# A change to a kernel

A Trainium2 kernel in raw Bass. Each change is traced through the code before it is run; then its result is given, and at the end why.

## The inputs

From the reference program:

~~~python
D_MODEL = 1024
BATCH = 1
SEQ = 256
DEPTH = 2
ROPE_THETA = 500000.0
NORM_EPS = 1e-6
QBLOCK = 128
N_BRANCH = 3
MLA_HEADS = 8
MLA_NOPE = 64
MLA_ROPE = 32
MLA_V = 64
MLA_Q_RANK = 384
MLA_KV_RANK = 256
HEAD_DIM = 64
PARTIAL_ROT_DIM = HEAD_DIM // 4
DIL_CONFIGS = ((128, 1), (512, 4), (2048, 16))
DIL_GROUPS = len(DIL_CONFIGS)
DIL_HEADS = 6
DIFF_HEADS = 4
D_FF = 2816
CONV_WIDTH = 3
GATE_COLS = N_BRANCH * D_MODEL
MLA_COLS = MLA_Q_RANK + MLA_KV_RANK + MLA_ROPE
DIL_COLS = DIL_GROUPS * 3 * DIL_HEADS * HEAD_DIM
DIFF_COLS = 3 * DIFF_HEADS * 2 * HEAD_DIM
IN_COLS = GATE_COLS + MLA_COLS + DIL_COLS + DIFF_COLS
SPLITS = [GATE_COLS, GATE_COLS + MLA_COLS, GATE_COLS + MLA_COLS + DIL_COLS]
MLA_OUT = MLA_HEADS * MLA_V
DIL_OUT = DIL_HEADS * HEAD_DIM
DIFF_OUT = DIFF_HEADS * 2 * HEAD_DIM
kernel_name = 'hybrid_mla_dilated_diff_encoder'
_drawn_inputs = setup_inputs
def setup_inputs(seed: int = 0) -> dict:
    key = jax.random.key(seed)
    ks = jax.random.split(key, 24)
    f32 = jnp.float32
    def nrm(k, shape, scale):
        return jax.random.normal(k, shape, f32) * scale
    def gain(k, n):
        return 1.0 + 0.02 * jax.random.normal(k, (DEPTH, n), f32)
    x = jax.random.normal(ks[0], (BATCH, SEQ, D_MODEL), f32)
    positions = jnp.arange(SEQ, dtype=jnp.int32)[None, :] + jax.random.randint(ks[1], (BATCH, 1), 0, 1024, dtype=jnp.int32)
    return {
        'x': x,
        'positions': positions,
        'attn_pre_norm': gain(ks[2], D_MODEL),
        'w_in': nrm(ks[3], (DEPTH, D_MODEL, IN_COLS), D_MODEL ** -0.5),
        'mla_q_norm': gain(ks[4], MLA_Q_RANK),
        'mla_w_uq': nrm(ks[5], (DEPTH, MLA_Q_RANK, MLA_HEADS * (MLA_NOPE + MLA_ROPE)), MLA_Q_RANK ** -0.5),
        'mla_kv_norm': gain(ks[6], MLA_KV_RANK),
        'mla_w_ukv': nrm(ks[7], (DEPTH, MLA_KV_RANK, MLA_HEADS * (MLA_NOPE + MLA_V)), MLA_KV_RANK ** -0.5),
        'diff_lambda': nrm(ks[8], (DEPTH, 4, HEAD_DIM), 0.1),
        'diff_subln': gain(ks[9], 2 * HEAD_DIM),
        'w_branch_mla': nrm(ks[10], (DEPTH, MLA_OUT, D_MODEL), MLA_OUT ** -0.5),
        'w_branch_dil': nrm(ks[11], (DEPTH, DIL_OUT, D_MODEL), DIL_OUT ** -0.5),
        'w_branch_diff': nrm(ks[12], (DEPTH, DIFF_OUT, D_MODEL), DIFF_OUT ** -0.5),
        'w_out': nrm(ks[13], (DEPTH, D_MODEL, D_MODEL), D_MODEL ** -0.5),
        'attn_post_norm': gain(ks[14], D_MODEL),
        'ffn_pre_norm': gain(ks[15], D_MODEL),
        'w_up': nrm(ks[16], (DEPTH, D_MODEL, 2 * D_FF), D_MODEL ** -0.5),
        'ffn_conv': nrm(ks[17], (DEPTH, CONV_WIDTH, 2 * D_FF), CONV_WIDTH ** -0.5),
        'w_down': nrm(ks[18], (DEPTH, D_FF, D_MODEL), D_FF ** -0.5),
        'ffn_post_norm': gain(ks[19], D_MODEL),
    }
def setup_inputs(seed=0):
    import zlib
    import numpy as np
    out = dict(_drawn_inputs(seed))
    spreads = {}
    factors = {'mla_q_norm': 8.0,
     'mla_kv_norm': 8.0,
     'ffn_post_norm': 3.623,
     'diff_lambda': 3.863,
     'diff_subln': 8.0}
    for name, (base, spread) in spreads.items():
        noise = np.random.default_rng([zlib.crc32(name.encode()), seed]).standard_normal(out[name].shape)
        drawn = base * np.exp(spread * noise) if base else spread * noise
        out[name] = __import__('jax').numpy.asarray(drawn.astype(out[name].dtype))
    for name, factor in factors.items():
        out[name] = (out[name] * factor).astype(out[name].dtype)
    return out
~~~

## The kernel

This version passes the check below. Parts that the changes do not touch are left out, as marked.

~~~python
from contextlib import ExitStack
import math
import numpy as np
import concourse.bass as bass
from concourse import mybir
F32 = mybir.dt.float32
F32R = mybir.dt.float32r
BF16 = mybir.dt.bfloat16
I32 = mybir.dt.int32
ALU = mybir.AluOpType
ACT = mybir.ActivationFunctionType
AX = mybir.AxisListType
P = 128
D = 1024
SEQ = 256
DEPTH = 2
NT = SEQ // P
KD = D // P
# ... lines 19 to 25 left out
D_FF = 2816
# ... lines 27 to 29 left out
DIFF0 = DIL0 + DIL_G * 3 * DIL_H * HD
MLA_SCALE = float(QK_M) ** -0.5
SCALE = float(HD) ** -0.5
MASKED = -(2.0 ** 100)
NB = 4
# ... lines 35 to 46 stand in the diff
    for c in range(2):
        pieces += [("mla", c, k, 4, 336) for k in (0, 4)]
    pieces += [("diff", 0, k, 4, 512) for k in (0, 4)]
    pieces += [("diff", 1, 0, 4, 512), ("uq", 0, 0, 3, 384), ("diff", 1, 4, 4, 512), ("uq", 1, 0, 3, 384)]
    pieces += [("diff", 2, 0, 4, 512), ("ukv", 0, 0, 2, 512), ("diff", 2, 4, 4, 512), ("ukv", 1, 0, 2, 512)]
# ... lines 52 to 66 left out
PIECES = plan_pieces()
NPIECE = len(PIECES)
OUT0 = PIECES.index(("out", 0, 0, 4, 512))
UP0 = PIECES.index(("up", 0, 0, 8, 256))
# ... lines 71 to 74 left out
    kind, c, k0, nk, _ = PIECES[n]
    if kind in ("uq", "ukv") or (k0 + nk == 8 and ((kind == "diff" and c < 2) or (kind == "dil" and c % 3 < 2))):
# ... lines 77 to 153 left out
def plan_tiles():
    tiles, first = [], {}
    for n, (kind, c, k0, nk, cols) in enumerate(PIECES):
# ... lines 157 to 162 left out
        order = [(h, t) for t in range(NT) for h in range(halves)] if kind == "down" else [(h, t) for h in range(halves) for t in range(NT)]
# ... lines 164 to 178 left out
    kind, c = TILES[m][0:2]
# ... lines 180 to 183 left out
def emptied(n):
# ... lines 185 to 188 left out
    return who, sum(1 for m in DONE_ORDER[:DONE_ORDER.index(n) + 1] if (TILES[m][0] in BY_DVE) == (who == "dve"))
def emptied_by_dve(m):
    return sum(1 for x in DONE_ORDER[:DONE_ORDER.index(m) + 1] if TILES[x][0] in BY_DVE)
# ... lines 192 to 197 left out
SRING = 4
TURN_BANKS = {"attn": [(0, 2), (2, 2), (4, 2), (6, 2)], "merged": [(0, 2), (2, 2), (4, 2), (6, 2)],
              "latent": [(0, 2), (2, 2), (4, 1)]}
TURN_BEFORE = {"attn": 0, "latent": 8, "merged": 11, "ffn": 15}
TURN_STEP = {"attn": 2, "latent": 1, "merged": 1, "ffn": 1}
# ... lines 203 to 209 stand in the diff
    out, rest = [], 2 * math.pi
    for _ in range(3):
        e = math.floor(math.log2(rest))
        q = 2.0 ** (e - 7)
        c = math.floor(rest / q) * q
# ... lines 215 to 219 left out
def build_trunk(nc, a, out):
    with ExitStack() as ctx:
        def sb(name, shape, dt=F32, scope=ctx):
            return scope.enter_context(nc.sbuf_tensor(name, shape, dt))
        def sem(name):
            return ctx.enter_context(nc.semaphore(name))
        sb("pad_512", [P, 96])
        x = sb("x_rows", [P, NT, D])
        hT_hi = sb("hT_hi", [P, KD, SEQ], F32R)
        hT_lo = sb("hT_lo", [P, KD, SEQ], F32R)
# ... lines 230 to 233 left out
        ident = sb("ident", [P, P])
# ... lines 235 to 246 left out
        roots = sb("roots", [P, 6])
# ... lines 248 to 264 left out
        with ExitStack() as two:
# ... lines 266 to 272 left out
            xn = sb("x_normed", [P, NT, D], scope=two)
# ... lines 274 to 286 left out
            ang = sb("ang", [P, NT, 16], scope=five)
            turns = sb("turns", [P, NT, 16], scope=five)
            inv_freq = sb("inv_freq", [P, 16], scope=five)
        with ExitStack() as four:
            conv = sb("conv_out", [P, 2, 2, 512], scope=four)
# ... lines 292 to 297 stand in the diff
        bank = [ctx.enter_context(nc.psum_tensor(f"bank{i}", [P, 512], F32)) for i in range(8)]
        S_BANK, O_BANK = (bank[4], bank[5]), bank[7]
        def t_bank(n):
            return bank[6 + n % 2] if n < N_EARLY else bank[6]
        def dil_place(i):
# ... lines 303 to 316 left out
        raw_landed = [sem(f"raw_landed{i}") for i in range(RING)]
        hi_done, lo_done, piece_used = sem("hi_done"), sem("lo_done"), sem("piece_used")
        tile_full, tile_emptied_act, tile_emptied_dve = sem("tile_full"), sem("tile_emptied_act"), sem("tile_emptied_dve")
        roped = sem("roped")
        turn_full, turn_hi, turn_emptied = sem("turn_full"), sem("turn_hi"), sem("turn_emptied")
        t_full, t_emptied = sem("t_full"), sem("t_emptied")
        score_full, max_done, exp_done, probs_ready = sem("score_full"), sem("max_done"), sem("exp_done"), sem("probs_ready")
# ... lines 324 to 330 stand in the diff
        roots_ready = sem("roots_ready")
        merged_ready = sem("merged_ready")
        post_squares, x_ready = sem("post_squares"), sem("x_ready")
        conv_mid, conv_done = sem("conv_mid"), sem("conv_done")
        gelu_done, g_ready, g_hi_done, g_lo_done = sem("gelu_done"), sem("g_ready"), sem("g_hi_done"), sem("g_lo_done")
        gain_landed = sem("gain_landed")
        x_landed = sem("x_landed")
        positions_landed, parameters_landed, par_turned = sem("positions_landed"), sem("parameters_landed"), sem("par_turned")
        attn_gain_landed = sem("attn_gain_landed")
        lambda_landed = sem("lambda_landed")
        ident_ready, distance_ready, class_ready, masks_ready = sem("ident_ready"), sem("distance_ready"), sem("class_ready"), sem("masks_ready")
        angles, tables, lam_sums, lam_exps = sem("angles"), sem("tables"), sem("lam_sums"), sem("lam_exps")
        seeded = sem("seeded")
        par_ready, out_landed = sem("par_ready"), sem("out_landed")
        slot_claimed, key_claimed = sem("slot_claimed"), sem("key_claimed")
# ... lines 346 to 350 left out
        def weight_source(l, kind, c, k0, nk, cols):
            if kind in ("mla", "diff", "dil", "gate"):
                c0 = {"mla": MLA0 + 336 * c, "diff": DIFF0 + 512 * c, "dil": DIL0 + 384 * c, "gate": 512 * c}[kind]
                src = a["w_in"]
            elif kind == "uq":
                src, c0 = a["mla_w_uq"], 384 * c
            elif kind == "ukv":
                src, c0 = a["mla_w_ukv"], 512 * c
            elif kind in ("bmla", "bdil", "bdiff"):
                src, c0 = a["w_branch_" + kind[1:]], 0
            elif kind == "out":
                src, c0 = a["w_out"], 512 * c
            elif kind == "up":
                src, c0 = a["w_up"], (c % 2) * D_FF + 256 * (c // 2)
            else:
                src, c0, k0 = a["w_down"], 0, 2 * c
# ... lines 367 to 375 left out
        def own_order2(cols):
            return cols.rearrange("p (c j r) -> p c r j", c=2, r=4)
        def by_class2(cols):
            return cols.rearrange("p (c r j) -> p c r j", c=2, r=4)
        def class_rows(dram):
            view = dram[0].rearrange("(j r) d -> r j d", r=4)
            return [(slice(64 * (r % 2), 64 * (r % 2) + 64), r // 2, view[r]) for r in range(4)]
        def wait_tile(eng, l, m):
            if m in GROUP_END:
                eng.wait_ge(piece_used, l * NPIECE + (RING + GROUP_END[m] + 1))
# ... lines 386 to 392 stand in the diff
            return bank[((4, 5, 6, 7), (2, 3, 4, 5))[t][k // 2]][:, (k % 2) * P:(k % 2 + 1) * P]
        def store_rows(eng, r_odd):
            for t in range(NT):
                for h in range(2):
                    s = slice(h * 512, h * 512 + 512)
                    part, t_of, dst = class_rows(out)[2 * t + r_odd]
                    eng.wait_ge(x_ready, X_START + 8 * DEPTH - 4 + 2 * t + h + 1)
# ... lines 400 to 402 left out
        def _(sp):
# ... lines 404 to 406 left out
            for l in range(DEPTH):
                for n, piece in enumerate(PIECES):
                    if l or n >= RING:
                        sp.wait_ge(lo_done, l * NPIECE + (n + 1))
# ... lines 411 to 416 left out
                    sp.dma_start(cut(raw, n), weight_source(l, *piece)).then_inc(raw_landed[n % RING], 16)
# ... lines 418 to 420 left out
        def _(pool):
# ... lines 422 to 463 left out
            def root(l, key, squared, count, first):
# ... lines 465 to 471 left out
                nc.gpsimd.tensor_tensor(roots[:, j:j + 1], mean_squares[:, j:j + 1], minus_half[:], ALU.pow).then_inc(roots_ready, 1)
            for l in range(DEPTH):
# ... lines 474 to 476 left out
                nc.gpsimd.tensor_tensor(half_rstd, rstd_attn, half[:].broadcast_to([P, 2]), ALU.mult).then_inc(rstd_done, 1)
# ... lines 478 to 485 left out
                for n in DONE_ORDER:
                    kind, c, _, t = TILES[n]
                    if kind == "mla" and c == 1:
# ... lines 489 to 491 left out
                        if t == NT - 1:
                            pool.drain()
                            pool.wait_ge(latent_means, l + 1)
                            nc.gpsimd.tensor_tensor(inverse_roots[:, 0:4], mean_eps[:, 0:4], minus_half[:].broadcast_to([P, 4]), ALU.pow).then_inc(latent_roots, 1)
# ... lines 496 to 518 left out
        def _(act):
# ... lines 520 to 533 left out
            def split_hi(l, n):
                nk, cols = PIECES[n][3:5]
                act.wait_ge(raw_landed[n % RING], (l * (NPIECE // RING) + (n // RING + 1)) * 16)
                act.wait_ge(piece_used, l * NPIECE + (n + 1))
                nc.scalar.activation(w_hi[:, n % RING, 0:nk * cols], raw[:, n % RING, 0:nk * cols], ACT.Copy).then_inc(hi_done, 1)
            def empty_tile(l, n):
# ... lines 540 to 543 left out
                src = bank[n % NB]
# ... lines 545 to 569 left out
            def empty_t(l, key):
# ... lines 571 to 589 left out
                elif what == "tp":
# ... lines 591 to 593 left out
                    else:
                        pair, qt, part = dil_place(i)
# ... lines 596 to 600 left out
                    if 8 <= i < 16:
                        nc.scalar.activation(probsT[:, slot, 0:2, :].rearrange("p k (t q) -> p t k q", t=2),
                                             T_BANK[:].rearrange("p (t k q) -> p t k q", t=2, k=2), ACT.Copy).then_inc(t_emptied, 1)
                    else:
                        nc.scalar.activation(probsT[:, slot, :, qt * P:qt * P + P], T_BANK[:].rearrange("p (b q) -> p b q", b=4),
                                             ACT.Copy).then_inc(t_emptied, 1)
                else:
                    nc.scalar.activation(diff_o[:, i, :], T_BANK[:], ACT.Copy, scale=par_all[:, l, G_SUB:G_SUB + 1]).then_inc(t_emptied, 1)
                    act.wait_ge(t_emptied, BASE + l * NTB + (n + 1))
                    nc.scalar.activation(diff_oT[:, 0, :, i * P:i * P + P], diff_o[:, i, :].rearrange("p (h q) -> p h q", h=4),
                                         ACT.Copy).then_inc(diff_hi, 1)
            def empty_turn(l, what):
# ... lines 613 to 616 left out
                for b, (k0, nk) in enumerate(TURN_BANKS[what]):
# ... lines 618 to 622 left out
                    act.wait_ge(turn_full, l * NTURN + m)
                    src = bank[4 + b]
# ... lines 625 to 633 left out
            def ffn_hi(l, t, pairs):
                for pair in pairs:
                    act.wait_ge(turn_full, l * NTURN + (TURN_BEFORE["ffn"] + FFN_FULL.index((t, pair)) + 1))
                    for k in (2 * pair, 2 * pair + 1):
                        last = nc.scalar.activation(tile_tokens(hT_hi[:, k, :], t), turned_bank(t, k).rearrange("p (h j) -> p j h", h=2), ACT.Copy,
                                                    scale=par_all[:, l, PRE_F + k:PRE_F + k + 1])
                    last.then_inc(turn_hi, 1)
            def begin_hi(l, t, pairs):
                for pair in pairs:
                    act.wait_ge(turn_full, l * NTURN + (4 * t + pair + 1))
                    for k in (2 * pair, 2 * pair + 1):
# ... lines 645 to 650 stand in the diff
                for t in range(NT):
                    last = nc.scalar.activation(xn[:, t, :], x[:, t, :], ACT.Square, scale=1.0 / 32, accum_out=ss[:, 2 * t:2 * t + 1])
                last.then_inc(squares, 1)
            def post_square(l, which, t, h):
                wait_tile(act, l, post_tile(which, t, h))
                nc.scalar.activation(xn[:, t, h * 512:h * 512 + 512], bank[post_tile(which, t, h) % NB][:], ACT.Square, scale=1.0 / 32,
                                     accum_out=ss[:, 4 + 2 * t + h:5 + 2 * t + h]).then_inc(post_squares, 1)
            def pre_square(l, t):
                for h in range(2):
                    act.wait_ge(x_ready, l * 8 + (X_START + 2 * t + h + 1))
                    last = nc.scalar.activation(xn[:, t, h * 512:h * 512 + 512], x[:, t, h * 512:h * 512 + 512], ACT.Square, scale=1.0 / 32,
                                                accum_out=ss[:, 2 * t + h:2 * t + h + 1])
                    last.then_inc(ffn_squares, 1)
            for l in range(DEPTH):
                for step in STEPS:
                    what = step[0]
                    if what == "pre":
                        if l:
                            split_hi(l, 2)
# ... lines 670 to 674 left out
                        if l == 0:
                            lambda_exps()
                    elif what == "turn" and (l == 0 or step[1] != "attn"):
                        empty_turn(l, step[1])
                    elif what == "mid":
# ... lines 680 to 691 stand in the diff
                            split_hi(l + 1, 1)
                        for t in range(NT):
                            for h in range(2):
                                post_square(l, 1, t, h)
                        if l + 1 < DEPTH:
                            begin_hi(l + 1, 0, range(4))
                            begin_hi(l + 1, 1, range(4))
                    elif what == "latent":
                        for t in range(NT):
                            act.wait_ge(tile_emptied_act, l * N_ACT + 4)
                            nc.scalar.activation(xn[:, t, 0:Q_RANK], mla_seq[:, t, 0:Q_RANK], ACT.Square,
                                                 accum_out=ss[:, 2 * t:2 * t + 1])
                            nc.scalar.activation(xn[:, t, 512:512 + KV_RANK], mla_seq[:, t, Q_RANK:Q_RANK + KV_RANK], ACT.Square,
# ... lines 705 to 725 left out
                    elif what == "pv":
                        g = step[1]
                        if g < 4 or g >= 8:
                            act.wait_ge(o_full, l * NPV + (g + 1))
                            if g < 4:
                                nc.scalar.activation(mla_oT[:, g, 0, :], O_BANK[:, 0:SEQ], ACT.Copy).then_inc(o_hi, 1)
                            else:
                                nc.scalar.activation(dil_oT[:, g - 8, 0, :], O_BANK[:, 0:SEQ], ACT.Copy).then_inc(o_hi, 1)
                    elif what == "w":
                        n = step[1]
                        kind, c, k0, nk, cols = PIECES[n]
                        if n + 2 < NPIECE and n != UP0 - 1 and (l == 0 or n):
                            split_hi(l, n + 2)
                        if kind == "out" and c == 0 and k0 == 4:
                            for t in range(NT):
# ... lines 741 to 762 stand in the diff
                                empty_tile(l, m)
            store_rows(act, 1)
        @block.vector
        def _(dve):
            V = nc.vector
            V.sem_inc(lo_done, RING)
            for started in (tile_emptied_dve, conv_done, o_emptied):
                V.sem_inc(started, BASE)
            V.sem_inc(x_ready, X_START)
# ... lines 772 to 776 left out
            V.tensor_copy(par_all[:, :, PRE_A:PRE_A + 8], bank[0][:, 0:16].rearrange("p (l c) -> p l c", l=DEPTH)).then_inc(par_ready, 1)
            dve.drain()
            def rope_angles():
# ... lines 780 to 803 left out
                V.tensor_scalar(turns[:], turns[:], math.pi / 2, None, ALU.add).then_inc(angles, 1)
            def other_classes():
# ... lines 806 to 810 left out
                V.tensor_scalar(other_class, other_class, 0.0, MASKED, ALU.is_gt, ALU.mult).then_inc(class_ready, 1)
# ... lines 812 to 818 left out
            def lambda_sums():
# ... lines 820 to 822 left out
                V.tensor_reduce(lam_sum[:], lam_prod[:], AX.X, ALU.add).then_inc(lam_sums, 1)
# ... lines 824 to 829 left out
            def split_lo(l, n):
                nk, cols = PIECES[n][3:5]
                s = slice(0, nk * cols)
                dve.wait_ge(hi_done, l * NPIECE + (n + 1))
                V.tensor_tensor(w_lo[:, n % RING, s], raw[:, n % RING, s], w_hi[:, n % RING, s].bitcast(F32), ALU.subtract).then_inc(lo_done, 1)
            def empty_turn(l, what):
                for b, (k0, nk) in enumerate(TURN_BANKS[what]):
# ... lines 837 to 841 left out
                    dve.wait_ge(turn_hi, l * NTURN + m)
                    src = bank[4 + b]
                    if what == "merged":
                        last = V.scalar_tensor_tensor(out=hT_lo[:, k0:k0 + 2, :], in0=src[:].rearrange("p (k q) -> p k q", k=2), scalar=0.5,
                                                      in1=hT_hi[:, k0:k0 + 2, :].bitcast(F32), op0=ALU.mult, op1=ALU.subtract)
                    else:
                        hi, lo = (latT_hi, latT_lo) if what == "latent" else (hT_hi, hT_lo)
                        g0 = {"attn": PRE_A, "latent": G_Q}[what]
                        for k in range(nk):
                            last = V.scalar_tensor_tensor(out=lo[:, k0 + k, :], in0=src[:, k * SEQ:(k + 1) * SEQ],
                                                          scalar=par_all[:, l, g0 + k0 + k:g0 + k0 + k + 1],
                                                          in1=hi[:, k0 + k, :].bitcast(F32), op0=ALU.mult, op1=ALU.subtract)
                    last.then_inc(turn_emptied, TURN_STEP[what])
            def ffn_lo(l, t, pair):
                dve.wait_ge(turn_hi, l * NTURN + (TURN_BEFORE["ffn"] + FFN_HI.index((t, pair)) + 1))
                for k in (2 * pair, 2 * pair + 1):
                    last = V.scalar_tensor_tensor(out=tile_tokens(hT_lo[:, k, :], t), in0=turned_bank(t, k).rearrange("p (h j) -> p j h", h=2),
# ... lines 859 to 870 stand in the diff
                    for k in (2 * pair, 2 * pair + 1):
                        cols = slice(t * P, (t + 1) * P)
                        last = V.scalar_tensor_tensor(out=hT_lo[:, k, cols], in0=begun_bank(t, k), scalar=par_all[:, l, PRE_A + k:PRE_A + k + 1],
                                                      in1=hT_hi[:, k, cols].bitcast(F32), op0=ALU.mult, op1=ALU.subtract)
                    last.then_inc(turn_emptied, 1)
            def negmax_of(l, p):
# ... lines 877 to 881 left out
                for i in (2 * p, 2 * p + 1):
# ... lines 883 to 887 left out
                    else:
                        qt = dil_place(i)[1]
                        V.tensor_tensor_reduce(out=probs[:, b, :], in0=S_BANK[b][:], in1=mask[:, qt, :], scale=-1.0, scalar=3.0e38,
                                               op0=ALU.add, op1=ALU.min, accum_out=negmax[:, 2 * b:2 * b + 1]).then_inc(max_done, 1)
# ... lines 892 to 915 left out
            def empty_o(l, g):
                if g < 4:
                    dve.wait_ge(o_hi, l * 7 + (g + 1))
                    V.tensor_tensor(mla_oT[:, g, 1, :], O_BANK[:, 0:SEQ], mla_oT[:, g, 0, :].bitcast(F32), ALU.subtract).then_inc(o_emptied, 1)
# ... lines 920 to 923 left out
                else:
                    pair = g - 8
                    dve.wait_ge(o_hi, l * 7 + (5 + pair))
                    V.tensor_tensor(dil_oT[:, pair, 1, :], O_BANK[:, 0:SEQ], dil_oT[:, pair, 0, :].bitcast(F32), ALU.subtract).then_inc(o_emptied, 1)
# ... lines 928 to 935 left out
                if g == 7:
                    dve.drain()
                    V.tensor_scalar(mean_eps[:, 0:8], ss[:, 0:8], 1.0 / P, EPS, ALU.mult, ALU.add).then_inc(head_means, 1)
            def normalise_heads(l):
                dve.wait_ge(head_roots, l + 1)
                for t in range(NT):
                    rows = diff_o[:, t, :].rearrange("p (h d) -> p h d", h=4)
                    V.tensor_tensor(rows, rows, inverse_roots[:, 4 * t:4 * t + 4].rearrange("p (h o) -> p h o", o=1).broadcast_to([P, 4, P]),
                                    ALU.mult).then_inc(diff_rows, 1)
            def pre_attn(l):
                dve.wait_ge(squares, l + 1)
                V.tensor_scalar(mean_eps[:, 0:2], ss[:, 0:4:2], EPS, None, ALU.add).then_inc(attn_means, 1)
            def post_gained(l, which, t, h):
# ... lines 949 to 951 left out
                V.tensor_tensor(post_scratch(which, t)[:, s], bank[m % NB][:], post_gain[:, s], ALU.mult).then_inc(tile_emptied_dve, 1)
            def post_scratch(which, t):
                return square_ffn[:] if which else merged[:, t, :]
            def post_add(l, which, t):
# ... lines 956 to 958 left out
                for h in range(2):
                    s = slice(h * 512, h * 512 + 512)
                    V.scalar_tensor_tensor(out=x[:, t, s], in0=post_scratch(which, t)[:, s], scalar=roots[:, j:j + 1], in1=x[:, t, s],
                                           op0=ALU.mult, op1=ALU.add).then_inc(x_ready, 1)
            def empty_branch(l, n):
                kind = PIECES[n][0]
                f = first_of(n)
                for m in range(f, f + 4):
# ... lines 967 to 970 left out
                    if kind == "bmla":
                        V.scalar_tensor_tensor(out=merged[:, t, s], in0=gates[:, t, g0:g0 + 512], scalar=1.0, in1=bank[m % NB][:],
                                               op0=ALU.add, op1=ALU.mult).then_inc(tile_emptied_dve, 1)
                    else:
                        gs = gates[:, t, g0:g0 + 512]
                        V.scalar_tensor_tensor(out=gs, in0=gs, scalar=1.0, in1=bank[m % NB][:],
                                               op0=ALU.add, op1=ALU.mult).then_inc(tile_emptied_dve, 1)
# ... lines 978 to 981 left out
            for l in range(DEPTH):
                for step in STEPS:
# ... lines 984 to 997 left out
                        empty_turn(l, step[1])
                        if step[1] == "merged":
                            split_lo(l, OUT0 + 1)
                    elif what == "mid":
# ... lines 1002 to 1014 stand in the diff
                            split_lo(l + 1, 1)
                        for t in range(NT):
                            dve.drain()
                            if t == 0:
# ... lines 1019 to 1046 left out
                    elif what == "td":
                        t = step[1]
                        dve.wait_ge(diff_hi, l * 2 + (t + 1))
                        V.tensor_tensor(diff_oT[:, 1, :, t * P:t * P + P], diff_o[:, t, :].rearrange("p (h q) -> p h q", h=4),
                                        diff_oT[:, 0, :, t * P:t * P + P].bitcast(F32), ALU.subtract).then_inc(diff_lo, 1)
                    elif what == "w":
                        n = step[1]
                        kind, c, k0, nk, cols = PIECES[n]
                        if n + 2 < NPIECE and n not in (OUT0 - 1, UP0 - 1) and (l == 0 or n):
                            split_lo(l, n + 2)
                        if kind in ("bmla", "bdiff", "bdil") and k0 + nk == K_TOTAL[kind]:
                            empty_branch(l, n)
                        elif kind == "out" and c == 0 and k0 == 4:
                            dve.wait_ge(gain_landed, (l * 2 + 1) * 16)
                            for t in range(NT):
# ... lines 1062 to 1072 stand in the diff
                            for j in range(2):
                                ch = 22 * b + 2 * u + j
                                o = j * SEQ
# ... lines 1076 to 1088 stand in the diff
            pe.sem_inc(piece_used, RING)
            pe.wait_ge(ident_ready, 1)
            def keep_clock(steps, into):
                for _ in range(steps):
                    PE.transpose(into, ident[:], ident[:])
            keep_clock(WARM_UP, bank[7][:, 0:P])
            pe.wait_ge(attn_gain_landed, 16)
            for l in range(DEPTH):
                last = PE.transpose(bank[0][:, 8 * l:8 * l + 8], par_rows[0:8, 3 * DEPTH + l, :], ident[0:8, 0:8])
            last.then_inc(par_turned, 1)
            keep_clock(WARM_UP_LOAD, bank[7][:, 0:P])
# ... lines 1100 to 1107 left out
            def passes(dst, lhs, rhs_hi, rhs_lo, start, stop):
                PE.matmul(dst, lhs[1], rhs_hi, start=start, stop=False)
                PE.matmul(dst, lhs[0], rhs_lo, start=False, stop=False)
                return PE.matmul(dst, lhs[0], rhs_hi, start=False, stop=stop)
# ... lines 1112 to 1128 left out
            def wait_turned(l, kind, c, k):
# ... lines 1130 to 1133 left out
                pe.wait_ge(turn_emptied, l * NTURN + (TURN_BEFORE[what] + TURN_STEP[what] * (kk // 2 + 1)))
            def use_first(n):
                hi, lo = cut(w_hi, n), cut(w_lo, n)
                k0, cols = PIECES[n][2], PIECES[n][4]
                left = [(k0 + k, t) for k in range(4) for t in range(NT)]
                if n == 0:
# ... lines 1140 to 1145 left out
                    pe.wait_ge(lo_done, 1 + RING)
# ... lines 1147 to 1149 left out
                else:
                    pe.wait_ge(lo_done, n + 1 + RING)
# ... lines 1152 to 1156 left out
                last.then_inc(piece_used, 1)
            def use_piece(l, n):
# ... lines 1159 to 1162 left out
                kind, c, k0, nk, cols = PIECES[n]
                if n in JOINED:
                    return
                parts = [n - 1, n] if n - 1 in JOINED else [n]
                hi, lo = cut(w_hi, n), cut(w_lo, n)
                pe.wait_ge(lo_done, l * NPIECE + (n + 1 + RING))
# ... lines 1169 to 1183 stand in the diff
                width = cols // halves
                if kind == "down":
                    f = NTILE - 4
                    pe.wait_ge(g_lo_done, l * NU + (c + 1))
                    start, stop = c == 0, c == NU - 1
                else:
                    f = first_of(n)
                    start, stop = PIECES[parts[0]][2] == 0, k0 + nk == K_TOTAL[kind]
                if kind == "bmla" or kind == "bdil":
                    pe.wait_ge(o_emptied, BASE + l * NPV + (4 if kind == "bmla" else NPV))
                if kind == "bdiff":
                    pe.wait_ge(diff_lo, l * 2 + 2)
                for m in range(f, f + NT * halves):
                    h, t = TILES[m][2:4]
                    if start:
                        if m >= NB:
# ... lines 1200 to 1202 left out
                            else:
                                pe.wait_ge(tile_emptied_dve, BASE + l * N_DVE + count)
                        else:
                            pe.wait_ge(tile_emptied_dve, BASE + l * N_DVE + 0)
                    for part in parts:
                        hi, lo = cut(w_hi, part), cut(w_lo, part)
# ... lines 1209 to 1216 left out
                        if m == f + NT * halves - 1:
                            last.then_inc(piece_used, 1)
                    if stop and m not in GROUP_END:
                        last.then_inc(tile_full, 1)
            def begin(l):
                pe.wait_ge(conv_done, BASE + l * 2 * NU)
                def turn_x(t):
                    for k in range(KD):
                        if k % 4 == 0:
                            pe.wait_ge(x_ready, l * 8 + (2 * t + k // 4 + 1))
                        if t == 1 and k in (4, 6):
                            pe.wait_ge(turn_emptied, l * NTURN + (k // 2 - 2 + 1))
# ... lines 1229 to 1231 left out
                def part(n, t):
                    hi, lo = cut(w_hi, n), cut(w_lo, n)
                    k0, cols = PIECES[n][2], PIECES[n][4]
                    pe.wait_ge(lo_done, l * NPIECE + (n + 1 + RING))
                    if n == 0:
                        pe.wait_ge(tile_emptied_dve, BASE + l * N_DVE - 3 + t)
                    for k in range(4):
                        if k % 2 == 0:
                            pe.wait_ge(turn_emptied, l * NTURN + (4 * t + (k0 + k) // 2 + 1))
# ... lines 1241 to 1246 left out
                part(0, 1).then_inc(piece_used, 1)
                part(1, 1).then_inc(piece_used, 1)
            def turn(l, what):
                before = TURN_BEFORE[what]
                if what == "attn":
                    pe.wait_ge(conv_done, BASE + l * 2 * NU)
                else:
                    pe.wait_ge(turn_emptied, l * NTURN + before)
# ... lines 1255 to 1257 left out
                if what == "merged":
                    pe.wait_ge(o_emptied, BASE + l * NPV + NPV)
                    pe.wait_ge(t_emptied, BASE + l * NTB + NTB)
                banks = TURN_BANKS[what]
                if what == "merged" or (what == "attn" and l == 0):
                    order = [(b, t) for b in range(len(banks)) for t in range(NT)]
                else:
                    order = [(b, t) for t in range(NT) for b in range(len(banks))]
                for b, t in order:
# ... lines 1267 to 1270 left out
                    if b % 2 == 0:
                        if what == "attn":
                            pe.wait_ge(x_landed, 16 * 4)
                            pe.wait_ge(x_ready, l * 8 + (2 * t + h + 1))
# ... lines 1275 to 1277 left out
                    for k in range(nk):
                        last = PE.transpose(bank[4 + b][:, k * SEQ + t * P:k * SEQ + t * P + P],
                                            rows[:, t, (k0 + k) * P:(k0 + k + 1) * P], ident[:])
                    if t == NT - 1:
                        last.then_inc(turn_full, TURN_STEP[what])
                if what in WAITS and (l or what != "attn"):
                    keep_clock(WAITS[what][NT], bank[3][:, 0:P])
            def turn_ffn(l, t):
# ... lines 1286 to 1295 stand in the diff
                n = T_OF[key]
                pe.wait_ge(t_emptied, BASE + l * NTB + (max(n - 1, 0) if n < N_EARLY else n))
                if key == ("tq", 0):
                    pe.wait_ge(turn_emptied, l * NTURN + TURN_BEFORE["merged"])
                return t_bank(n)
            def wait_heads(l, i):
# ... lines 1302 to 1308 left out
                pe.wait_ge(t_emptied, BASE + l * NTB + (last + 1))
            def scores(l, p):
# ... lines 1311 to 1332 left out
                else:
                    pair, qt = dil_place(2 * p)[0:2]
# ... lines 1335 to 1343 left out
            def products(l, g):
                last_turned = 2 * g + 1 if g < 8 else 16 + 4 * (g - 8) + 3
                pe.wait_ge(t_emptied, BASE + l * NTB + (T_OF[("tp", last_turned)] + 1))
                if g == 0:
                    pe.wait_ge(turn_emptied, l * NTURN + TURN_BEFORE["merged"])
                pe.wait_ge(o_emptied, BASE + l * NPV + g)
# ... lines 1350 to 1362 left out
                else:
                    pair = g - 8
# ... lines 1365 to 1427 left out
    kind, c = PIECES[n][0:2]
# ... lines 1429 to 1449 left out
~~~

## The check

Each version is built for the chip and then run in the instruction-level simulator with its race detector on. The run must end, and the outputs must be finite and agree with the reference within bounds. A version can fail by a data race, a semaphore race, a deadlock, NaN or inf, wrong values, a read of memory that it has not written, or a refusal by the build. The simulator fills memory that was never written with NaN and refuses most reads of bytes that still belong to an earlier tile. The race detector takes semaphore waits and drains, with what follows from them, as order. Queue order serves between TensorE's matmuls and transposes, except in the row-tile case below; on another engine it does not order a compute instruction's write after an earlier compute instruction's read, whatever the distance. It also counts as data races, when nothing orders them, two engines on one PSUM bank and 32-partition quadrant, reads included; two matmuls from different row tiles of one tiling mode into one bank and quadrant; and two Pool instructions in which different Q7 cores both read or both write the same 16 partitions, the cores being counted from each operand's start partition. A wait on an engine's compute instruction covers its earlier compute instructions. Most reads of SBUF or PSUM bytes last written under another tensor's name are refused, padding included.

## Change 1, to the kernel above

~~~diff
--- before.py
+++ after.py
@@ -35,12 +35,12 @@
 X_START = 4
 BASE = 1
 WAITS = {"attn": (4, 14, 22)}
-MID_WAIT = 24
+MID_WAIT = 14
 WARM_UP = 12
 WARM_UP_LOAD = 14
 RING = 3
 LAG = 2
-G_RING = 3
+G_RING = 2
 NU = D_FF // 256
 def plan_pieces():
     pieces = []
@@ -203,7 +203,7 @@
 NTURN = 23
 FFN_FULL = [(t, pair) for t in range(NT) for pair in range(4)]
 FFN_HI = FFN_FULL
-FFN_LO = [(0, 0), (0, 1), (1, 0), (1, 1), (0, 2), (1, 2), (0, 3), (1, 3)]
+FFN_LO = [(t, pair) for pair in range(4) for t in range(NT)]
 NPAR = 3 * FT * 2 + 22 + 1
 PRE_A, PRE_F, G_Q, G_KV, G_SUB, LAM = 132, 140, 148, 151, 153, 154
 def pieces_2pi():
@@ -292,6 +292,7 @@
             g_hi = sb("g_hi", [P, G_RING, 512], F32R, scope=four)
             g_lo = sb("g_lo", [P, G_RING, 512], F32R, scope=four)
             square_ffn = sb("square_ffn", [P, D], scope=four)
+            up_scaled = sb("up_scaled", [P, 2, 2, SEQ], scope=four)
         with ExitStack() as six:
             sb("pad_six", [P, 5120], scope=six)
             par_rows = sb("par_rows", [44, 4 * DEPTH, P], scope=six)
@@ -324,7 +325,8 @@
         o_full, o_hi, o_emptied = sem("o_full"), sem("o_hi"), sem("o_emptied")
         diff_rows, diff_hi, diff_lo = sem("diff_rows"), sem("diff_hi"), sem("diff_lo")
         squares, rstd_done = sem("squares"), sem("rstd_done")
-        ffn_squares, xn_done = sem("ffn_squares"), sem("xn_done")
+        ffn_squares = sem("ffn_squares")
+        root_rows_ready, scales_full, up_scaled_done = sem("root_rows_ready"), sem("scales_full"), sem("up_scaled_done")
         lat_squares, lat_normed = sem("lat_squares"), sem("lat_normed")
         attn_means, latent_means, latent_roots = sem("attn_means"), sem("latent_means"), sem("latent_roots")
         head_means, head_roots = sem("head_means"), sem("head_roots")
@@ -386,7 +388,13 @@
             else:
                 eng.wait_ge(tile_full, l * NFULL + full_count(m))
         def turned_bank(t, k):
-            return bank[((0, 1, 6, 7), (2, 3, 0, 1))[t][k // 2]][:, (k % 2) * P:(k % 2 + 1) * P]
+            return bank[((0, 1, 6, 7), (2, 3, 5, 0))[t][k // 2]][:, (k % 2) * P:(k % 2 + 1) * P]
+        def up_half(c, j):
+            if c == 0:
+                return bank[(4, 2)[j]][:, 0:SEQ]
+            return bank[4 + c % 4][:, j * SEQ:(j + 1) * SEQ]
+        root_rows = xn[:, 0, 0:NT * P].rearrange("p (t q) -> p t q", t=NT)
+        token_scale = xn[:, 0, 512:512 + SEQ]
         def tile_tokens(cols, t):
             return cols.rearrange("p (j r) -> p j r", r=4)[:, :, 2 * t:2 * t + 2]
         def begun_bank(t, k):
@@ -645,6 +653,11 @@
                         last = nc.scalar.activation(hT_hi[:, k, t * P:(t + 1) * P], begun_bank(t, k), ACT.Copy,
                                                     scale=par_all[:, l, PRE_A + k:PRE_A + k + 1])
                     last.then_inc(turn_hi, 1)
+            def gated_hi(l, u):
+                act.wait_ge(g_ready, l * NU + (u + 1))
+                if u >= G_RING:
+                    act.wait_ge(piece_used, l * NPIECE + (RING + PIECES.index(("down", u - G_RING, 0, 2, 1024)) + 1))
+                nc.scalar.activation(by_class2(g_hi[:, u % G_RING, :]), own_order2(conv[:, u % 2, 1, :]), ACT.Copy).then_inc(g_hi_done, 1)
             def pre_attn(l):
                 act.wait_ge(x_landed, 16 * 4)
                 act.wait_ge(x_ready, X_START + l * 8)
@@ -680,12 +693,11 @@
                         post_square(l, 0, 0, 1)
                         pre_square(l, 0)
                         post_square(l, 0, 1, 1)
-                        ffn_hi(l, 0, (0, 1))
+                        ffn_hi(l, 0, range(4))
+                        ffn_hi(l, 1, range(4))
+                        split_hi(l, UP0 + 1)
                         pre_square(l, 1)
-                        ffn_hi(l, 0, (2, 3))
-                        ffn_hi(l, 1, range(4))
                         act.dma_start(post_gain[:], a["ffn_post_norm"][l, :].partition_broadcast(P)).then_inc(gain_landed, 16)
-                        split_hi(l, UP0 + 1)
                     elif what == "end":
                         if l + 1 < DEPTH:
                             split_hi(l + 1, 0)
@@ -741,22 +753,21 @@
                                 post_square(l, 0, t, 0)
                         if kind == "up":
                             u, b = c // 2, c % 2
-                            act.wait_ge(piece_used, l * NPIECE + (RING + n + 1))
-                            if u >= 2:
+                            act.wait_ge(up_scaled_done, l * 2 * NU + (c + 1))
+                            if b == 1 and u >= 2:
                                 act.wait_ge(g_lo_done, l * NU + (u - 1))
                             for j in range(2):
                                 ch = 22 * b + 2 * u + j
-                                last = nc.scalar.activation(conv[:, u % 2, b, j * SEQ:(j + 1) * SEQ],
-                                                            bank[4 + c % 4][:, j * SEQ:(j + 1) * SEQ], ACT.Copy,
+                                last = nc.scalar.activation(conv[:, u % 2, b, j * SEQ:(j + 1) * SEQ], up_scaled[:, c % 2, j, :], ACT.Copy,
                                                             scale=par_all[:, l, 44 + ch:45 + ch])
                             last.then_inc(conv_mid, 1)
-                            if c % 2 == 1:
+                            if b == 1:
                                 act.wait_ge(conv_done, BASE + l * 2 * NU + c)
                                 nc.scalar.activation(conv[:, u % 2, 0, :], conv[:, u % 2, 0, :], ACT.Gelu_apprx_tanh).then_inc(gelu_done, 1)
-                                act.wait_ge(g_ready, l * NU + (u + 1))
-                                if u >= G_RING:
-                                    act.wait_ge(piece_used, l * NPIECE + (RING + PIECES.index(("down", u - G_RING, 0, 2, 1024)) + 1))
-                                nc.scalar.activation(by_class2(g_hi[:, u % G_RING, :]), own_order2(conv[:, u % 2, 1, :]), ACT.Copy).then_inc(g_hi_done, 1)
+                                if u:
+                                    gated_hi(l, u - 1)
+                        elif kind == "down" and c == NU - 1 - LAG:
+                            gated_hi(l, NU - 1)
                         elif kind != "down" and k0 + nk == K_TOTAL[kind] and kind not in BY_DVE:
                             f = first_of(n)
                             for m in range(f, f + tiles_of(n)):
@@ -859,12 +870,32 @@
                                                   scalar=par_all[:, l, PRE_F + k:PRE_F + k + 1],
                                                   in1=tile_tokens(hT_hi[:, k, :], t).bitcast(F32), op0=ALU.mult, op1=ALU.subtract)
                 last.then_inc(turn_emptied, 1)
-            def pre_scale(l, t):
+            def root_row(l, t):
                 j = ROOT["pre", t]
                 dve.wait_ge(roots_ready, l * 6 + (j + 1))
-                for h in range(2):
-                    s = slice(h * 512, h * 512 + 512)
-                    V.tensor_scalar(xn[:, t, s], x[:, t, s], roots[:, j:j + 1], None, ALU.mult).then_inc(xn_done, 1)
+                V.tensor_scalar(root_rows[:, t, :], ident[:], 0.0, roots[:, j:j + 1], ALU.mult, ALU.add).then_inc(root_rows_ready, 1)
+            def scale_rows(l):
+                dve.wait_ge(scales_full, l + 1)
+                for t in range(NT):
+                    V.tensor_copy(tile_tokens(token_scale, t), bank[3][:, t * P:(t + 1) * P].rearrange("p (h j) -> p j h", h=2))
+                dve.drain()
+            def scale_up(l, n, c):
+                dve.wait_ge(piece_used, l * NPIECE + (RING + n + 1))
+                if c == 0:
+                    scale_rows(l)
+                    for j in range(2):
+                        last = V.tensor_tensor(up_scaled[:, c % 2, j, :], up_half(c, j), token_scale, ALU.mult)
+                else:
+                    last = V.tensor_tensor(up_scaled[:, c % 2, :, :], bank[4 + c % 4][:].rearrange("p (j q) -> p j q", j=2),
+                                           token_scale.rearrange("p (o q) -> p o q", o=1).broadcast_to([P, 2, SEQ]), ALU.mult)
+                last.then_inc(up_scaled_done, 1)
+            def gated(l, u):
+                dve.wait_ge(gelu_done, l * NU + (u + 1))
+                V.tensor_tensor(conv[:, u % 2, 1, :], conv[:, u % 2, 1, :], conv[:, u % 2, 0, :], ALU.mult).then_inc(g_ready, 1)
+            def gated_lo(l, u):
+                dve.wait_ge(g_hi_done, l * NU + (u + 1))
+                V.tensor_tensor(by_class2(g_lo[:, u % G_RING, :]), own_order2(conv[:, u % 2, 1, :]),
+                                by_class2(g_hi[:, u % G_RING, :].bitcast(F32)), ALU.subtract).then_inc(g_lo_done, 1)
             def begin_lo(l, t, pairs):
                 for pair in pairs:
                     dve.wait_ge(turn_hi, l * NTURN + (4 * t + pair + 1))
@@ -1002,13 +1033,11 @@
                         for t in range(NT):
                             post_gained(l, 0, t, 1)
                             post_add(l, 0, t)
-                            if t == 1:
-                                ffn_lo(l, 0, 0)
-                                ffn_lo(l, 0, 1)
-                            pre_scale(l, t)
-                        for t, pair in FFN_LO[2:]:
+                        for t, pair in FFN_LO:
                             ffn_lo(l, t, pair)
+                        root_row(l, 0)
                         split_lo(l, UP0 + 1)
+                        root_row(l, 1)
                     elif what == "end":
                         if l + 1 < DEPTH:
                             split_lo(l + 1, 0)
@@ -1062,11 +1091,17 @@
                                 post_gained(l, 0, t, 0)
                         elif kind == "up":
                             u, b = c // 2, c % 2
+                            scale_up(l, n, c)
+                            if b == 0 and u >= 2:
+                                gated_lo(l, u - 2)
+                            if b == 1 and u >= 1:
+                                gated(l, u - 1)
                             dve.wait_ge(conv_mid, l * 2 * NU + (c + 1))
+                            dve.drain()
+                            cv, src = conv[:, u % 2, b, :], up_scaled[:, c % 2, :, :].rearrange("p j q -> p (j q)")
                             for j in range(2):
                                 ch = 22 * b + 2 * u + j
                                 o = j * SEQ
-                                cv, src = conv[:, u % 2, b, :], bank[4 + c % 4]
                                 V.scalar_tensor_tensor(out=cv[:, o + 1:o + SEQ], in0=src[:, o:o + SEQ - 1], scalar=par_all[:, l, ch:ch + 1],
                                                        in1=cv[:, o + 1:o + SEQ], op0=ALU.mult, op1=ALU.add)
                             dve.drain()
@@ -1076,13 +1111,11 @@
                                 last = V.scalar_tensor_tensor(out=cv[:, o:o + SEQ - 1], in0=src[:, o + 1:o + SEQ], scalar=par_all[:, l, 88 + ch:89 + ch],
                                                               in1=cv[:, o:o + SEQ - 1], op0=ALU.mult, op1=ALU.add)
                             last.then_inc(conv_done, 1)
-                            if c % 2 == 1:
-                                dve.drain()
-                                dve.wait_ge(gelu_done, l * NU + (u + 1))
-                                V.tensor_tensor(conv[:, u % 2, 1, :], conv[:, u % 2, 1, :], conv[:, u % 2, 0, :], ALU.mult).then_inc(g_ready, 1)
-                                dve.wait_ge(g_hi_done, l * NU + (u + 1))
-                                V.tensor_tensor(by_class2(g_lo[:, u % G_RING, :]), own_order2(conv[:, u % 2, 1, :]),
-                                                by_class2(g_hi[:, u % G_RING, :].bitcast(F32)), ALU.subtract).then_inc(g_lo_done, 1)
+                        elif kind == "down" and c == NU - 1 - LAG:
+                            gated_lo(l, NU - 2)
+                            gated(l, NU - 1)
+                            dve.drain()
+                            gated_lo(l, NU - 1)
         @block.tensor
         def _(pe):
             PE = nc.tensor
@@ -1169,15 +1202,21 @@
                 if kind == "up":
                     u, b = c // 2, c % 2
                     if c >= 4:
-                        pe.wait_ge(conv_done, BASE + l * 2 * NU + (c - 3))
-                    for j in range(2):
-                        for k in range(8):
-                            if c == 0 and j == 0 and k % 2 == 0:
-                                last_of = max(FFN_LO.index((t, k // 2)) for t in range(NT))
-                                pe.wait_ge(turn_emptied, l * NTURN + (TURN_BEFORE["ffn"] + last_of + 1))
-                            last = passes(bank[4 + c % 4][:, j * SEQ:(j + 1) * SEQ],
-                                          (hi[:, k, j * P:(j + 1) * P], lo[:, k, j * P:(j + 1) * P]),
-                                          hT_hi[:, k, :], hT_lo[:, k, :], k == 0, k == 7)
+                        pe.wait_ge(up_scaled_done, l * 2 * NU + (c - 3))
+                    order = [(k, j) for k in range(8) for j in range(2)] if c == 0 else [(k, j) for j in range(2) for k in range(8)]
+                    for k, j in order:
+                        if c == 0 and j == 0 and k % 2 == 0:
+                            last_of = max(FFN_LO.index((t, k // 2)) for t in range(NT))
+                            pe.wait_ge(turn_emptied, l * NTURN + (TURN_BEFORE["ffn"] + last_of + 1))
+                        last = passes(up_half(c, j), (hi[:, k, j * P:(j + 1) * P], lo[:, k, j * P:(j + 1) * P]),
+                                      hT_hi[:, k, :], hT_lo[:, k, :], k == 0, k == 7)
+                    if c == 0:
+                        last.then_inc(piece_used, 1)
+                        pe.wait_ge(root_rows_ready, l * NT + NT)
+                        for t in range(NT):
+                            last = PE.matmul(bank[3][:, t * P:(t + 1) * P], root_rows[:, t, :], ident[:], start=True, stop=True)
+                        last.then_inc(scales_full, 1)
+                        return
                     last.then_inc(piece_used, 1)
                     return
                 halves = 2 if cols == 1024 else 1
@@ -1286,10 +1325,10 @@
                 pe.wait_ge(tile_emptied_dve, BASE + l * N_DVE + emptied_by_dve(post_tile(0, 1, t)))
                 for k in range(KD):
                     if k % 4 == 0:
-                        pe.wait_ge(xn_done, l * 4 + (2 * t + k // 4 + 1))
-                    if t == 1 and k in (4, 6):
-                        pe.wait_ge(turn_emptied, l * NTURN + (TURN_BEFORE["ffn"] + FFN_LO.index((0, k // 2 - 2)) + 1))
-                    last = PE.transpose(turned_bank(t, k), xn[:, t, k * P:(k + 1) * P], ident[:])
+                        pe.wait_ge(x_ready, l * 8 + (X_START + 2 * t + k // 4 + 1))
+                    if t == 1 and k == 6:
+                        pe.wait_ge(turn_emptied, l * NTURN + (TURN_BEFORE["ffn"] + FFN_LO.index((0, 0)) + 1))
+                    last = PE.transpose(turned_bank(t, k), x[:, t, k * P:(k + 1) * P], ident[:])
                     if k % 2 == 1:
                         last.then_inc(turn_full, 1)
             def wait_t(l, key):
~~~

### Trace

1. The diff, hunk by hunk.
 - Constants: `MID_WAIT` 24 to 14, `G_RING` 3 to 2.
 - `FFN_LO` is reordered pair-major.
 - SBUF: `up_scaled` [P,2,2,256] is added in scope `four`.
 - Semaphores: `xn_done` leaves; `root_rows_ready`, `scales_full`, `up_scaled_done` arrive.
 - `turned_bank` for t=1 becomes banks 2, 3, 5, 0; `up_half` puts c=0 in banks 4 and 2; `root_rows` and `token_scale` are views of `xn[:, 0]`.
 - ACT: `gated_hi` is added, the "mid" order changes, and "up" copies from `up_scaled`.
 - DVE: `pre_scale` becomes `root_row`; `scale_rows`, `scale_up`, `gated` and `gated_lo` are added; the gate product moves one or more steps later, with its tail at down c=8.
 - PE: "up" waits on `up_scaled_done`, c=0 runs k-major and adds two matmuls into bank 3, and `turn_ffn` transposes `x`.

2. Space. `up_scaled` is 2*2*256*4 = 4096 B. `g_hi` and `g_lo` each lose 512*4 = 2048 B, so scope `four` keeps its size of 24576 B. The lines placing `xn` against that scope are left out; the unchanged total raises no evidence of a new overlap.

3. Arithmetic of the deferred norm. `root_rows[k, :]` is 0*ident + root[k]. The matmul with `ident` gives out[m, n] = root[n] on all partitions, fp32 on both sides. `tile_tokens` reorders it as it does the transposes. Multiplying the up product by the token root equals scaling the rows beforehand. This closes.

4. Transposed banks. For t=1, k=6 writes bank 0 after `turn_emptied` reaches 15+0+1, which is `ffn_lo(0,0)`, itself after the ACT read. DVE then wants (1,0), whose transposes at k=0,1 precede that wait on PE, so no cycle forms. `MID_WAIT` aside, bank 5 was last used by the merged turn, emptied before the out products of k=2 and later. Where `MID_WAIT` is spent is left out, so its bank is not judged.

5. Up c=0. At k=0 the wait is 15+1+1, covering (0,0) and (1,0), so bank 2 is free before j=1. Two open groups sit in two different banks, so neither `start` clears the other. Bank 3 is released by the k=2 wait before the scale matmuls. Down c=0 writes banks 0 to 3 after `g_lo_done` of 1; `gated_lo(0)` is issued at c=4, behind `scale_rows` and `scale_up(0)` on DVE. Closed.

6. `xn` reuse. `root_row(0)` waits on the "pre" root, computed from `pre_square(0)`, so the ACT writes of `xn[:, 0]` are past. The squares at "end" wait for the down tiles, behind all eleven `g_lo_done`, hence behind each `token_scale` read. `pre_square(1)` touches only `xn[:, 1]`. Closed.

7. `up_scaled` slots. `scale_up(c)` overwrites slot c%2. The ACT reader of c-2 was waited through `conv_mid`, and DVE's own readers of c-2 precede the drain of step c-1. The drain after `conv_mid` also covers `scale_up(c)` before the taps read it. PE at c=4 waits for `up_scaled_done` 1 before bank 4. Closed.

8. Ring of two. At up c=2u+1 ACT runs `gated_hi(u-1)`, waiting for down u-3, which lies before up 2u given the lag. At u=5, down 2 needs `g_lo_done` 3, given by `gated_lo(2)` at c=8. At the end `gated_hi(10)` needs down 8, which needs `gated_lo(8)` from c=20. No cycle.

9. Does `gated` still meet finished conv values in the middle? For u=5, `gated(4)` is issued at c=11. The taps of c=9 wrote `conv[:, 0, 1]`; step c=10 holds two drains after them. The in-place write of `gated(4)` is therefore ordered after those reads and writes. `gated_lo(4)` comes at c=12, after the c=11 drains. Closed for the middle trips.

10. Does the last unit meet them as well? At c=21, u=10, b=1, DVE ends with `last = V.scalar_tensor_tensor(out=cv[:, o:o + SEQ - 1], ... in1=cv[:, o:o + SEQ - 1] ...)` and `last.then_inc(conv_done, 1)`, on `conv[:, 0, 1]`. With lag 2, the step for down c=8 follows. DVE issues `split_lo`, `gated_lo(l, 9)`, `gated(l, 10)`, then its first `dve.drain()`. `gated(10)` reads and overwrites `conv[:, 0, 1, :]`. The removed block had a `dve.drain()` ahead of this product.

11. Could a semaphore close it? `gated(10)` waits for `gelu_done` of 11. That ACT instruction waits `conv_done >= BASE + l*22 + 21`, which is met by c=20; c=21 would make 22. `gated_lo(9)` waits for `g_hi_done` 10, whose ACT instruction waits for `g_ready` 10, from `gated(9)`, issued before the c=21 taps, and for down 7. `split_lo` of down 10 waits for `hi_done`, behind `raw_landed` and `piece_used` of up 21; the load waits for `lo_done` of up 21, which DVE issued two steps before the c=21 taps. None covers the final taps.

12. The intervening instructions do not help in the check. `gated(10)` writes bytes that the c=21 taps read through `in1=cv`, and queue order on DVE does not order a write after an earlier read at any distance. The Trainium skill's VectorE page also says that its DRAIN does not make a same-engine read after write safe, though it measured one intervening op as enough. The drain printed after `gated(10)` protects only `gated_lo(10)`.

13. Weighing. Banks, counts, ring slots and the norm algebra close. The undrained edge from the c=21 taps to `gated(l, NU - 1)` exists on every schedule in layer 0, with no semaphore path around it. The forecast is a data race on `conv_out` within DVE; the left-out placement of `xn` and `MID_WAIT` stays a smaller uncertainty.

Verdict before the run: it fails with a data race (chance of passing: 12 in 100).

### Result

The version failed with a data race.

~~~text
RaceCondition: Single-core race (core 0)
READ(conv_out) without proper synchronization with prior op WRITE(conv_out) which is DVE instruction #471, but this READ is only synchronized with DVE instructions through #470.
Prior Instruction I-3620 : DVE TensorScalarPtr out=[dt.float32@conv_out_set+512:[[2048, 128], [1, 255]]] in=[dt.float32@up_scaled_set+513:[[1024, 128], [1, 255]], dt.float32@par_all_set+130:[[310, 128], [1, 1]], dt.float32@conv_out_set+512:[[2048, 128], [1, 255]]] op0=AluOpType.mult reverse0=False op1=AluOpType.add reverse1=False apply_transpose=False is_tensor_scalar_addr=False is_scalar_tensor_tensor=True is_tensor_tensor_scan=False negate_second_output=False 
Current Instruction I-3627 : DVE TensorTensor wait:S[gelu_done]>=11 out=[dt.float32@conv_out_set+512:[[2048, 128], [1, 512]]] in=[dt.float32@conv_out_set+512:[[2048, 128], [1, 512]], dt.float32@conv_out_set:[[2048, 128], [1, 512]]] op=AluOpType.mult  update:S[g_ready]++1
~~~

## Trying a fix

Step 10 found this fault: I-3620, DVE instruction #471, is the j = 0 final tap of c = 21 writing `conv[:, 0, 1]`; I-3627, waiting for `gelu_done` 11, is `gated(l, NU - 1)`, covered only through #470. A drain or a covering wait must separate them; middle trips already have a drain.

~~~diff
--- before.py
+++ after.py
@@ -1114,4 +1114,5 @@
                         elif kind == "down" and c == NU - 1 - LAG:
                             gated_lo(l, NU - 2)
+                            dve.drain()
                             gated(l, NU - 1)
                             dve.drain()
~~~

The drain completes both final taps of c = 21, and the earlier edge reads, before `gated(l, NU - 1)` reads and overwrites `conv[:, 0, 1]`. It adds no semaphore count, space or new wait on another engine, and `gated_lo(l, NU - 2)` ahead of it already has its own wait. The remaining risk lies in what the stopped run had not reached: the layer end, layer 1 and the final values. The printed counts there close. Chance of passing: 88 in 100.

The patched version passed the check.

The run confirms the cause: with one more `dve.drain()` the version passes, layer 1 and the output values included; it was not run on a chip. The patch cures the fault and keeps all of the change. What it gives up is one overlap: `gated(l, NU - 1)` cannot begin until `gated_lo(l, NU - 2)` and the instructions before it have finished. A drain ahead of `gated_lo(l, NU - 2)`, which was not run, would order the same accesses.

## Why change 1 failed

The check's rule decides: on DVE, queue order does not stand in for a drain or a wait, or for what follows from one, between the taps' writes and the product's read. Before the change, the drain in the same up step supplied it. The Trainium skill's VectorE page found, in the cases it measured, that one intervening DVE op removes the stale read; `split_lo` and `gated_lo` stand between the last tap and the product, so on a chip harm is unlikely (not run).

The trace in hindsight. The forecast was right. Step 10 decided it, and step 11 closed the semaphore escapes. Step 11's "c=21 would make 22" holds only as a count above `BASE`. `V.sem_inc(started, BASE)`, run over `conv_done` too, starts the semaphore at 1, so in layer 0 ACT waits for 22, c=20 makes 22 and c=21 makes 23; the conclusion stands. Step 12 leads with the write after read; the message reports the read after write, which the same step also names. Step 10 rested on the left-out piece order for down c=8 following up c=21; the message fits it. The patched version settles the doubts in step 2 about where `xn` lies and in step 4 about `MID_WAIT`, as far as the simulator goes.

To carry over. When a software-pipelined product moves from its own step into later ones and its drain is deleted, check the epilogue trip separately: drains in the intervening steps that cover the middle trips may be missing after the last one.
